# A change to a kernel

A Trainium2 kernel in raw Bass. Each change is traced through the code before it is run; then its result is given, and at the end why.

## The inputs

From the reference program:

~~~python
D_MODEL = 1024
BATCH = 1
SEQ = 512
DEPTH = 2
DEC_BATCH = 1
DEC_SEQ = 64
PAST_LEN = 256
CHUNK = 64
EPS = 1e-6
ROPE_THETA = 10000.0
D_FF = 2816
NEG = -1e30
MLP_CHUNK = 128
A_GROUPS = 4
A_GDIM = 64
A_WIDTH = A_GROUPS * A_GDIM
B_HEADS = 8
B_KV_HEADS = 2
B_HEAD_DIM = 64
B_GROUP = B_HEADS // B_KV_HEADS
B_Q = B_HEADS * B_HEAD_DIM
B_KV = B_KV_HEADS * B_HEAD_DIM
WINDOW = 128
C_HEADS = 4
C_Q_LORA = 384
C_KV_LORA = 128
C_NOPE = 64
C_ROPE = 32
C_V = 64
MLA_Q_BLOCK = 128
SPLIT_SIZES = (A_WIDTH, A_WIDTH, B_Q, B_KV, B_KV, C_Q_LORA, C_KV_LORA, C_ROPE)
D_IN = sum(SPLIT_SIZES)
D_MIX = A_WIDTH + B_Q + C_HEADS * C_V
kernel_name = "hymba_chunk_stream_encoder_step"
_drawn_inputs = setup_inputs
def setup_inputs(seed: int = 0) -> dict:
    key = jax.random.key(seed)
    ks = iter(jax.random.split(key, 32))
    def nrm(shape, scale):
        return jax.random.normal(next(ks), shape, jnp.float32) * scale
    def gain(shape):
        return 1.0 + nrm(shape, 0.02)
    swa_c = min(WINDOW, PAST_LEN)
    return {
        "x_prompt": nrm((BATCH, SEQ, D_MODEL), 1.0),
        "x_sample": nrm((DEC_BATCH, DEC_SEQ, D_MODEL), 1.0),
        "cache_swa_k": nrm((DEPTH, DEC_BATCH, swa_c, B_KV_HEADS, B_HEAD_DIM), 1.0),
        "cache_swa_v": nrm((DEPTH, DEC_BATCH, swa_c, B_KV_HEADS, B_HEAD_DIM), 1.0),
        "cache_mla_ckv": nrm((DEPTH, DEC_BATCH, PAST_LEN, C_KV_LORA), 1.0),
        "cache_mla_kpe": nrm((DEPTH, DEC_BATCH, PAST_LEN, C_ROPE), 1.0),
        "norm_ffn1": gain((DEPTH, D_MODEL)),
        "w1_gate": nrm((DEPTH, D_MODEL, D_FF), D_MODEL ** -0.5),
        "w1_up": nrm((DEPTH, D_MODEL, D_FF), D_MODEL ** -0.5),
        "w1_down": nrm((DEPTH, D_FF, D_MODEL), D_FF ** -0.5),
        "norm_mix": gain((DEPTH, D_MODEL)),
        "w_in": nrm((DEPTH, D_MODEL, D_IN), D_MODEL ** -0.5),
        "cm_w_s": nrm((DEPTH, A_GROUPS, MLP_CHUNK, MLP_CHUNK), MLP_CHUNK ** -0.5),
        "cm_b": 1.0 + nrm((DEPTH, A_GROUPS, MLP_CHUNK), 0.1),
        "swa_sink": nrm((DEPTH, B_HEADS), 0.5),
        "mla_norm_q": gain((DEPTH, C_Q_LORA)),
        "mla_w_uq": nrm((DEPTH, C_Q_LORA, C_HEADS * (C_NOPE + C_ROPE)), C_Q_LORA ** -0.5),
        "mla_w_uk": nrm((DEPTH, C_HEADS, C_KV_LORA, C_NOPE), C_KV_LORA ** -0.5),
        "mla_w_uv": nrm((DEPTH, C_HEADS, C_KV_LORA, C_V), C_KV_LORA ** -0.5),
        "mla_norm_kv": gain((DEPTH, C_KV_LORA)),
        "w_out": nrm((DEPTH, D_MIX, D_MODEL), D_MIX ** -0.5),
        "norm_ffn2": gain((DEPTH, D_MODEL)),
        "w2_gate": nrm((DEPTH, D_MODEL, D_FF), D_MODEL ** -0.5),
        "w2_up": nrm((DEPTH, D_MODEL, D_FF), D_MODEL ** -0.5),
        "w2_down": nrm((DEPTH, D_FF, D_MODEL), D_FF ** -0.5),
        "norm_final": gain((D_MODEL,)),
    }
def setup_inputs(seed=0):
    import zlib
    import numpy as np
    out = dict(_drawn_inputs(seed))
    spreads = {}
    factors = {'norm_ffn1': 4.591,
     'swa_sink': 64.0,
     'mla_norm_q': 8.0,
     'mla_norm_kv': 2.875,
     'norm_ffn2': 5.832,
     'norm_final': 7.832,
     'cache_swa_k': 4.142,
     'cache_swa_v': 3.46,
     'cache_mla_ckv': 6.667,
     'cache_mla_kpe': 8.0,
     'cm_b': 4.206}
    for name, (base, spread) in spreads.items():
        noise = np.random.default_rng([zlib.crc32(name.encode()), seed]).standard_normal(out[name].shape)
        drawn = base * np.exp(spread * noise) if base else spread * noise
        out[name] = __import__('jax').numpy.asarray(drawn.astype(out[name].dtype))
    for name, factor in factors.items():
        out[name] = (out[name] * factor).astype(out[name].dtype)
    return out
~~~

## The kernel

This version passes the check below. Parts that the changes do not touch are left out, as marked.

~~~python
from contextlib import ExitStack
import concourse.bass as bass
import numpy as np
from concourse import mybir
F32 = mybir.dt.float32
F32R = mybir.dt.float32r
ACT = mybir.ActivationFunctionType
ALU = mybir.AluOpType
AX_X = mybir.AxisListType.X
P = 128
D_MODEL, D_FF, DEPTH = 1024, 2816, 2
SEQ, DEC = 512, 64
NT = SEQ + DEC
HALF = NT // 2
# ... lines 15 to 214 left out
        for engine, name in evacuated(prior):
# ... lines 216 to 252 left out
def build(nc, a, outs):
    ctx = ExitStack()
    with ctx:
# ... lines 256 to 279 left out
        sq_sum = sb("sq_sum", [P, NT])
# ... lines 281 to 388 left out
        ps = [ctx.enter_context(nc.psum_tensor(f"pair{p}", [P, 2, 512], F32)) for p in range(4)]
# ... lines 390 to 406 left out
        const_made, gains_T, gains_ready = sem("const_made"), sem("gains_transposed"), sem("gains_ready")
# ... lines 408 to 718 left out
        def _(act):
# ... lines 720 to 1000 left out
            def mixing(layer):
# ... lines 1002 to 1014 left out
                for step in MIX:
# ... lines 1016 to 1030 left out
                    if kind == "z":
                        dve_did(act, layer, f"{step}.0")
                        if arg == "ckv":
                            emit(nc.scalar.activation(sq_sum[:, :], ckvT[:, :], ACT.Square), "z:ckv.0")
                            copy(ckvT[:, :], ckvT[:, :], "z:ckv.1", scale=gains[:, bass.ds(layer + G_KV, 1)])
                        else:
                            c = int(arg[2:])
                            dst = sq_tmp if c == 0 else sq_sum
# ... lines 1039 to 1178 left out
        def _(pe):
# ... lines 1180 to 1201 left out
            def gate_up(layer, w, x_count):
# ... lines 1203 to 1244 left out
                def mean_square():
                    pe.wait_ge(sq_added, 2 * KD * layer + 1)
                    sum_quarters(ALONE, 1, [sq_sum])
# ... lines 1248 to 1405 left out
            def mixing(layer):
                s = ZIN
                for step in MIX:
# ... lines 1409 to 1437 left out
                    elif kind == "sumx":
                        pe.wait_ge(sq_added, 2 * KD * layer + (KD + 1))
                        mm = mean_of(sq_sum, p)
                    elif kind in ("sumkv", "sumq"):
                        src = {"sumkv": sq_sum, "sumq": sq_tmp}[kind]
# ... lines 1443 to 1507 left out
                        W = sum(n for _, n in keys)
                        for j in range(2):
                            r = slice(64 * j, 64 * j + 64)
                            nc.tensor.matmul(ps[p][0:nq, j, 0:W], qnT[pair][r, t0:t0 + nq], knT[pair][r, SEQ:KEYS] if i == 4 else knT[pair][r, 0:W],
                                             start=True, stop=False)
                        for k_pe, at0, col, n in ((ckpeT, 0, 0, PAST), (kpeT, SEQ, PAST, DEC)) if i == 4 else ((kpeT, 0, 0, W),):
                            for j in range(2):
                                r = slice(32 * (2 * pair + j), 32 * (2 * pair + j) + 32)
                                mm = nc.tensor.matmul(ps[p][0:nq, j, col:col + n], qpT[r, t0:t0 + nq], k_pe[r, at0:at0 + n],
                                                      start=False, stop=col + n == W)
                    elif kind in ("T", "MT"):
                        i, _, t0, nq, keys = (swa_unit if kind == "T" else mla_unit)(arg)
                        heads, wide = (4, 256) if kind == "T" else (2, 512)
                        w = 512 if kind == "T" else 2 * nq
                        stand_alone(pe)
                        for k, (tile, n) in enumerate(keys):
                            for j in range(heads):
                                mm = nc.tensor.transpose(flat(p)[0:n, k * w + j * nq:k * w + (j + 1) * nq],
                                                         probs[0:nq, j * wide + k * P:j * wide + k * P + n], ident[0:nq, 0:nq])
                    elif kind == "O":
                        i, jj, t0, nq, keys = swa_unit(arg)
                        for k, (tile, n) in enumerate(keys):
                            for g in range(2):
                                r = slice(64 * g, 64 * g + 64)
                                v = cv[:, r] if tile < 0 else v_tok[0:n, tile, r]
                                mm = nc.tensor.matmul(ps[p][r, 0, 0:2 * nq], v, probsT[buffer_of(step)][0:n, k * 512 + 2 * g * nq:k * 512 + 2 * (g + 1) * nq],
                                                      start=k == 0, stop=k == len(keys) - 1)
                    elif kind == "vc":
                        stand_alone(pe)
                        for n, t in enumerate(((0, 1, 2, 3), (4, 5, 6))[arg]):
                            keys = ckvT[:, t * P:(t + 1) * P] if t < 4 else cT[:, (t - 3) * P:(t - 2) * P] if t < 6 else ckvT[:, SEQ:NT]
                            rows = DEC if t == 6 else P
                            mm = nc.tensor.matmul(flat(p)[0:rows, n * 256:(n + 1) * 256], keys, wuv[:, :, :].rearrange("p h v -> p (h v)"), start=True, stop=True)
                    elif kind == "MO":
                        i, pair, t0, nq, keys = mla_unit(arg)
                        for k, (tile, n) in enumerate(keys):
                            row = tile if i < 4 else (4, 5, 6)[k]
                            for j in range(2):
                                c = slice((2 * pair + j) * C_V, (2 * pair + j + 1) * C_V)
                                mm = nc.tensor.matmul(ps[p][64 * j:64 * j + 64, 0, 0:nq], vc_tok[0:n, row, c],
                                                      probsT[buffer_of(step)][0:n, (2 * k + j) * nq:(2 * k + j + 1) * nq],
                                                      start=k == 0, stop=k == len(keys) - 1)
                    elif kind == "A":
                        mm = product(p, [(*tile_w(s, 4 * k + arg % 4), mh[:, k, :], ml[:, k, :]) for k in range(2)])
                    elif kind == "B":
                        mm = product(p, [(*tile_w(s, 2 * k + arg % 2), mh[:, 2 + k, :], ml[:, 2 + k, :]) for k in range(4)])
                    mm.then_inc(slot_used if step in SLOT_ENDS else pe_step, 1)
            def c_part(layer):
                for m in range(KD):
                    s, c = CC + m // 4, m % 4
                    if c == 0:
                        low_in(layer, s)
                    if m < 4:
                        for engine, name in evacuated(last_in_pair(MIX, m)):
                            (act_did if engine == "scalar" else dve_did)(pe, layer, name)
                    if m == 0:
                        dve_did(pe, layer, max((f"MO:{n}.0" for n in range(UNITS)), key=DVE_STEPS.index))
                    if m >= 4:
                        pe.wait_ge(h_ready, updates(layer, 1) + (m - 3))
                    tiles = [(*tile_w(s, 4 * k + c), mh[:, 6 + k, :], ml[:, 6 + k, :]) for k in range(2)]
                    mm = product(m % 4, tiles)
                    mm.then_inc(slot_used if c == 3 else c_part_done, 1)
            def x_transposes(m):
                if m == 3:
                    pe.wait_ge(gains_ready, 1)
                if m >= 4:
                    pe.wait_ge(h_ready, m - 1)
                for t, (t0, n) in enumerate(TILES):
                    if t == 0 and m % 2 == 0:
                        pe.wait_ge(x_in[m // 2], 2 * 16)
                    if t == 4 and m == 0:
                        pe.wait_ge(x_pad, 1)
                    dst = ps[X_PAIR[m]][:, 0, t * P:(t + 1) * P] if t < 4 else ps[X_PAIR[m]][:, 1, 0:P]
                    mm = nc.tensor.transpose(dst, x_tok[:, t, m * P:(m + 1) * P], ident[:, :])
                mm.then_inc(xT_done, 1)
            pe.wait_ge(const_made, 2)
            for n in range(3):
                nc.tensor.matmul(ps[0][:, 0, 0:HALF], sq_sum[:, 0:P], sq_sum[:, 0:HALF], start=True, stop=True)
            pe.wait_ge(ident_in, 16)
            pe.wait_ge(gain_rows_in, 16)
# ... lines 1588 to 1593 stand in the diff
                dst = ps[t % 4][0:n, m // 4, (m % 4) * P:(m % 4 + 1) * P]
                return nc.tensor.transpose(dst, y_in[:, m, t0:t0 + n], ident[:, :])
            def square_sum(t, src, first, end):
                t0, n = TILES[t]
                pair, bank = SUMS_AT[t]
                return nc.tensor.matmul(ps[pair][0:n, bank, HALF + t:HALF + t + 1], src[:, t0:t0 + n], mean_d[:, 0:1], start=first, stop=end)
            def early_tokens():
                pe.wait_ge(h_ready, last - 1)
                pe.wait_ge(y_ready, KD - 1)
                pe.wait_ge(last_h, 1)
                pe.wait_ge(sq_added, 2 * KD * DEPTH)
                pe.wait_ge(sq_made, last)
                for t in range(2):
                    square_sum(t, sq_sum, True, False)
                    mm = square_sum(t, sq_tmp, False, True)
                mm.then_inc(sum_done, 1)
                pe.wait_ge(y_ready, KD)
                for t in range(2):
                    for m in range(KD):
                        mm = y_chunk(t, m)
                    mm.then_inc(y_done, 1)
            for layer in range(DEPTH):
                gate_up(layer, 0, updates(layer, -1))
                down(layer, 0, F1D, 0)
                mixing(layer)
                c_part(layer)
                gate_up(layer, 1, updates(layer, 1))
                down(layer, 1, F2D, 2, early_tokens if layer + 1 == DEPTH else None)
            for m in range(KD - 1):
                y_chunk(2, m)
            pe.wait_ge(root_done, 4 * DEPTH + 1)
            pe.wait_ge(y_left, 2)
            pe.wait_ge(y_right, 2)
            for t in (2, 3, 4):
                square_sum(t, sq_sum, True, False)
            for m in range(KD - 1):
                y_chunk(4, m)
            pe.wait_ge(last_h, 2)
            for m in range(KD // 2, KD - 1):
                y_chunk(3, m)
            pe.wait_ge(sq_made, last + 1)
            for t in (2, 3, 4):
                mm = square_sum(t, sq_tmp, False, True)
            mm.then_inc(sum_done, 1)
            pe.wait_ge(y_ready, KD + 1)
            y_chunk(2, KD - 1).then_inc(y_done, 1)
            y_chunk(4, KD - 1)
            y_chunk(3, KD - 1)
            pe.wait_ge(root_done, 4 * DEPTH + 4)
            for m in range(KD // 2):
                mm = y_chunk(3, m)
            mm.then_inc(y_done, 2)
        @block.vector
        def _(dve):
            def absorb_low(m, count, x_count, gain_col):
                gain = gains[:, gain_col:gain_col + 1] if isinstance(gain_col, int) else gains[:, bass.ds(gain_col, 1)]
                dve.wait_ge(h_ready, count + 1)
                dve.wait_ge(xh_ready, x_count + 1)
                nc.vector.scalar_tensor_tensor(out=xl[:, m, :], in0=h[:, m, :], scalar=gain, in1=xh[:, m, :].bitcast(F32),
                                               op0=ALU.mult, op1=ALU.subtract).then_inc(x_ready, 1)
            def add_square(made, added):
                dve.wait_ge(sq_made, made + 1)
                dve.wait_ge(sq_added, added + 1)
                nc.vector.tensor_tensor(sq_sum[:, :], sq_sum[:, :], sq_tmp[:, :], ALU.add).then_inc(sq_added, 1)
            def add_out(m, p, scale):
                nc.vector.scalar_tensor_tensor(out=two_h(m), in0=halves(p), scalar=scale, in1=two_h(m),
                                               op0=ALU.mult, op1=ALU.add).then_inc(h_ready, 1)
            def add_down(ph, m, count):
                scratch = down_acc[:, 0:2, :]
                if m:
                    dve.wait_ge(h_part, H_PARTS * ph + (m if m < 5 else 6 if m == 5 else 8))
                if m >= 3:
                    dve.wait_ge(h_ready, count + (2, 4, 5, 6, 7)[m - 3])
                nc.vector.scalar_tensor_tensor(out=scratch, in0=halves(DOWN_PAIR[m]), scalar=0.5, in1=two(rms[:, :]),
                                               op0=ALU.mult, op1=ALU.mult).then_inc(out_scaled, 1)
                dve.wait_ge(out_scaled, ph * KD + (m + 1))
                if m >= 5:
                    dve.wait_ge(h_part, H_PARTS * ph + (m + 1))
                    dve.wait_ge(h_ready, count + m)
                ins = nc.vector.tensor_tensor(two_h(m), scratch, two_h(m), ALU.add)
# ... lines 1674 to 1765 left out
            def clear_sum(count):
                nc.vector.memset(sq_sum[:, :], 0.0).then_inc(cleared, 1)
# ... lines 1768 to 2089 left out
            def mixing(layer):
# ... lines 2091 to 2105 left out
                for step in MIX:
# ... lines 2107 to 2115 left out
                    if kind == "z":
# ... lines 2117 to 2131 left out
                        if arg.startswith("cq"):
# ... lines 2133 to 2137 left out
                            if c:
                                if c == 2:
                                    own("z:cq1.2")
                                emit(nc.vector.tensor_tensor(sq_tmp[:, :], sq_tmp[:, :], sq_sum[:, :], ALU.add), names[2])
# ... lines 2142 to 2262 left out
            nc.vector.memset(sq_sum[:, :], 0.0).then_inc(const_made, 1)
# ... lines 2264 to 2372 left out
~~~

## The check

Each version is built for the chip and then run in the instruction-level simulator with its race detector on. The run must end, and the outputs must be finite and agree with the reference within bounds. A version can fail by a data race, a semaphore race, a deadlock, NaN or inf, wrong values, a read of memory that it has not written, or a refusal by the build. The simulator fills memory that was never written with NaN and refuses most reads of bytes that still belong to an earlier tile.

## Change 1, to the kernel above

~~~diff
--- before.py
+++ after.py
@@ -1588,6 +1588,8 @@
             nc.tensor.transpose(ps[3][:, 1, 0:EARLY_ROWS], g_rows[0:EARLY_ROWS, :], ident[0:EARLY_ROWS, 0:EARLY_ROWS]).then_inc(gains_T, 1)
             for m in range(6):
                 x_transposes(m)
+                for n in range((0, 2, 0, 1, 0, 0)[m]):
+                    nc.tensor.matmul(ps[2 + n][:, 1, P:P + HALF], sq_sum[:, 0:P], sq_sum[:, 0:HALF], start=True, stop=True)
             last = updates(DEPTH, 0)
             def y_chunk(t, m):
                 t0, n = TILES[t]
~~~

### Trace

1. Single hunk, inside `for m in range(6)`, after `x_transposes(m)`: a loop of matmuls counted by `(0, 2, 0, 1, 0, 0)[m]`. Each writes `ps[2 + n][:, 1, P:P + HALF]` and reads `sq_sum[:, 0:P]` and `sq_sum[:, 0:HALF]`, with `start=True, stop=True`. No semaphore is waited on or incremented.

2. Trips by hand. HALF = (512+64)/2 = 288, so the columns are 128:416.
 - m=0: none.
 - m=1: n=0 writes pair 2 bank 1; n=1 writes pair 3 bank 1.
 - m=2: none.
 - m=3: n=0 writes pair 2 bank 1.
 - m=4 and m=5: none.
 
 That makes three matmuls in all.

3. Legality. Each pair is `[P, 2, 512]` F32, so one index of the middle dimension is 512 fp32, or 2 KiB: one bank. Columns 128:416 lie inside it. The stationary operand is 128 by 128 and the moving operand 128 by 288, both F32 in SBUF, and the output is F32. The existing warm-up uses the same shapes into `ps[0][:, 0, 0:HALF]`. Nothing here for the build to refuse.

4. Are the `sq_sum` bytes written before the read? The vector engine runs `nc.vector.memset(sq_sum[:, :], 0.0).then_inc(const_made, 1)`, and PE passes `pe.wait_ge(const_made, 2)` before the first warm-up. Another increment of that count is in left-out lines. The old warm-up's reads of the same bytes sit behind that wait, so never-written bytes are not the concern.

5. Who else uses pair 3 bank 1? The context line just above the loop is `nc.tensor.transpose(ps[3][:, 1, 0:EARLY_ROWS], g_rows[0:EARLY_ROWS, :], ...).then_inc(gains_T, 1)`. That result has to be carried out of PSUM by ScalarE or VectorE after `gains_T`, since GpSimd and DMA cannot reach PSUM. The reader itself is left out; its completion is what the name `gains_ready` marks, and PE consumes that in `if m == 3: pe.wait_ge(gains_ready, 1)`.

6. Does PE wait for that reader before the n=1 matmul of m=1? Waits on PE between the gain transpose and that matmul:
 - `x_transposes(0)` waits `x_in[0]` for 32 and, at t=4, `x_pad` for 1.
 - `x_transposes(1)` has m % 2 == 1, is not m=3 and is not m>=4: no wait.
 
 The `gains_ready` wait comes two trips later, at m=3. The input DMA and the pad say nothing of the gain evacuation. The matmul into `ps[3][:, 1, 128:416]` can therefore run while the other engine reads `ps[3][:, 1, 0:EARLY_ROWS]`.

7. Do disjoint columns help? Output columns begin at 128. A 128-row stationary output covers all four quadrants, so the quadrant is shared. The Trainium skill's PSUM page says any pairing of a TensorE write with a ScalarE or VectorE read on one bank and quadrant collides, including at disjoint columns, and that guarding goes by bank and quadrant. The gain data is not overwritten, since `start=True` clears bits and not data, but the access remains an unordered bank conflict.

8. Pair 2 bank 1 at m=1 and m=3: `x_transposes` writes `ps[X_PAIR[m]][:, 1, 0:P]` for its t=4 tile, then `mm.then_inc(xT_done, 1)` lets a reader evacuate it. If one of m=0..3 has X_PAIR 2, the m=3 matmul may meet that evacuation. X_PAIR is left out, so this stays open.

9. Second suspicion: is `sq_sum` still zero scratch while these matmuls read it? The old warm-ups preceded every `xT_done` increment, so a writer downstream of `xT_done` came after them by PE program order. The new reads at m=1 and m=3 follow the increment of m=0, and the m=3 one follows those of m=0..3. `add_square` writes `sq_sum` after `sq_made` and `sq_added`, and the squares come from `h`, made out of these transposes. While `x_transposes(4)` waits `h_ready` for 3, earlier chunks are already consumed. Nothing on PE signals that the new reads ended. The first writer for layer 0 is in left-out lines, so its exact wait is not settled, but an unordered read against write is likely.

10. Other effects. No semaphore count changes, so no wait is starved and no deadlock arises. The stray results in columns 128:416 are never read as printed: a later use of those banks begins with its own transposes or `start=True` products. Values would stay right on a lucky schedule.

11. Weighing. The foremost fault is the n=1 matmul of m=1 into pair 3 bank 1, two trips ahead of the `gains_ready` wait guarding that bank; the likely `sq_sum` race points the same way. The residual doubt is the unseen gain reader. The forecast is a failure by data race.

Verdict before the run: it fails with a data race (chance of passing: 8 in 100).

### Result

The version failed with a data race.

~~~text
PsumBankConflict: PSUM bank conflict (core 0): Activation READ(pair3) and the earlier PE WRITE(pair3) both use PSUM bank 7, partitions 0-31, and nothing orders them: the earlier instruction is PE instruction #16 and engine Activation is only synchronized with PE instructions through #4.
Prior Instruction I-3990 :  PE Matmult out=[dt.float32@pair3_set+640:[[1024, 128], [1, 288]]] in=[dt.float32@sq_sum_set:[[576, 128], [1, 288]], dt.float32@sq_sum_set:[[576, 128], [1, 128]]] start_tensor_calc=True stop_tensor_calc=True tile_size=(128, 128) tile_position=(0, 0) 
Current Instruction I-1196 : ACT Activation wait:S[gains_transposed]>=1 out=[dt.float32@gains_set:[[64, 128], [1, 16]]] in=[dt.float32@pair3_set+512:[[1024, 128], [1, 16]], 0, 1, 0] func=ActivationFunctionType.Copy  update:S[gains_ready]++1
~~~

## Trying a fix

Steps 5 to 7 found this fault: PE instruction #16, the n=1 product of m=1 into pair3 at +640, shares bank 7 with Activation I-1196's gain read at +512, ordered only through #4. The patch puts each filler behind its chunk's bank waits, where it has any, and gives it a constant operand because of step 9's likely `sq_sum` race.

~~~diff
--- before.py
+++ after.py
@@ -1573,4 +1573,6 @@
                 if m >= 4:
                     pe.wait_ge(h_ready, m - 1)
+                for _ in range((0, 0, 5, 0, 2, 0, 0, 0)[m]):
+                    nc.tensor.matmul(ps[X_PAIR[m]][:, 1, P:2 * P], ident[:, :], ident[:, :], start=True, stop=True)
                 for t, (t0, n) in enumerate(TILES):
                     if t == 0 and m % 2 == 0:
@@ -1589,6 +1591,4 @@
             for m in range(6):
                 x_transposes(m)
-                for n in range((0, 2, 0, 1, 0, 0)[m]):
-                    nc.tensor.matmul(ps[2 + n][:, 1, P:P + HALF], sq_sum[:, 0:P], sq_sum[:, 0:HALF], start=True, stop=True)
             last = updates(DEPTH, 0)
             def y_chunk(t, m):
~~~

The fillers stay between chunks 1 and 2 and between chunks 3 and 4, seven products of 128 columns for three of 288. Each uses the bank that its chunk's transposes write next, behind the same waits and before `xT_done`, so no reader can be active there. `ident` is already awaited and stays constant on the printed lines, and no count changes. The remaining risk is its left-out declaration, likely F32 and 128 by 128, as its use in the transposes suggests. Chance of passing: 92 in 100.

The patched version passed the check.

The run confirms the new placement of the fillers; the patched version was not run on a chip. The patch cures the bank conflict. It gives up fillers during the `h_ready` wait of m == 4, since those now follow it, and 288-column products. The `sq_sum` race was a guess at left-out writers, and the run does not test it because the operand changed too. "Behind the same waits" is not exact for m == 2: the printed lines have no wait on a bank there, and its five fillers come before the wait on `x_in[1]`, which orders input data and no reader. That the bank is free rests on the left-out `X_PAIR`.

## Why change 1 failed

The Trainium skill's PSUM page makes the unit bank × 32-partition quadrant: a TensorE write overlapping a ScalarE read there raises `PSUM_COLLISION`, and the reads mostly return wrong data. The gains could come out wrong on a chip whenever the two overlap; how often they would was not run.

Before the change, PE had no write printed as pair 3 between raising `gains_T` and its `gains_ready` wait; the pairs that the transposes of m == 0 to 2 write stand in the left-out `X_PAIR`.

The trace in hindsight. The forecast was right, and by the right cause, in steps 5 to 7. The result settles step 5's unseen reader: it is ScalarE.

Step 9 is false in "Nothing on PE signals that the new reads ended": `x_transposes(2)` raises `xT_done` after the m == 1 reads and `x_transposes(4)` raises it after the m == 3 read, and matmuls complete in program order. Whether the first writer of `sq_sum` waits for either count is in left-out lines, so "likely" there and in step 11 was a guess. The patched version reads `ident` instead and leaves it unsettled. Step 8 rested on the left-out `X_PAIR`. It stays open too, since the patched version has no filler between the transposes of m == 3 and the `h_ready` wait of m == 4.

To carry over. When a filler matmul is moved into a PSUM bank, find the other engines' reads and writes of that bank and quadrant and check that each is ordered before or after the matmul, by a wait or a chain of waits, whatever the columns.
